# A change to a kernel

A Trainium2 kernel in Tile. Each change is traced through the code before it is run; then its result is given, and at the end why.

## The inputs

From the reference program:

~~~python
D_MODEL = 1024
BATCH = 1
SEQ = 256
DEPTH = 2
MIX_WIDTH = D_MODEL
MLA_HEADS = 8
MLA_V = (MIX_WIDTH // 2) // MLA_HEADS
MLA_NOPE = 64
MLA_ROPE = 32
MLA_Q_LORA = D_MODEL // 4
MLA_KV_LORA = D_MODEL // 8
FOX_HEADS = 8
FOX_HEAD_DIM = (MIX_WIDTH // 2) // FOX_HEADS
FOX_W = FOX_HEADS * FOX_HEAD_DIM
IN_SPLITS = (MLA_Q_LORA, MLA_KV_LORA, MLA_ROPE, FOX_W, FOX_W, FOX_W, FOX_HEADS)
IN_COLS = sum(IN_SPLITS)
Q_BLOCK = 128
ROPE_THETA = 10000.0
D_FF = D_MODEL * 7 // 2
N_EXPERTS = 8
TOP_K = 2
EPS = 1e-6
kernel_name = "hybrid_mla_fox_adaln_moe_trunk"
_drawn_inputs = setup_inputs
def setup_inputs(seed: int = 0) -> dict:
    key = jax.random.key(seed)
    ks = jax.random.split(key, 24)
    L, LD, LM = DEPTH, (DEPTH + 1) // 2, DEPTH // 2
    D, F, E = D_MODEL, D_FF, N_EXPERTS
    def nrm(k, shape, scale):
        return jax.random.normal(k, shape, jnp.float32) * scale
    def gain(k, shape):
        return 1.0 + 0.05 * jax.random.normal(k, shape, jnp.float32)
    positions = (jnp.arange(SEQ, dtype=jnp.int32)[None, :]
                 + jax.random.randint(ks[2], (BATCH, 1), 0, 1024, dtype=jnp.int32))
    return {
        "x": nrm(ks[0], (BATCH, SEQ, D), 1.0),
        "c": nrm(ks[1], (BATCH, D), 1.0),
        "positions": positions,
        "ada_w": nrm(ks[3], (L, D, 6 * D), 0.5 * D ** -0.5),
        "ada_b": nrm(ks[4], (L, 6 * D), 0.02),
        "attn_norm_g": gain(ks[5], (L, D)),
        "w_in": nrm(ks[6], (L, D, IN_COLS), D ** -0.5),
        "q_norm_g": gain(ks[7], (L, MLA_Q_LORA)),
        "w_uq": nrm(ks[8], (L, MLA_Q_LORA, MLA_HEADS * (MLA_NOPE + MLA_ROPE)), MLA_Q_LORA ** -0.5),
        "kv_norm_g": gain(ks[9], (L, MLA_KV_LORA)),
        "w_ukv": nrm(ks[10], (L, MLA_KV_LORA, MLA_HEADS * (MLA_NOPE + MLA_V)), MLA_KV_LORA ** -0.5),
        "fox_forget_b": jax.random.uniform(ks[11], (L, FOX_HEADS), jnp.float32, 1.0, 4.0),
        "mla_out_g": gain(ks[12], (L, MLA_HEADS * MLA_V)),
        "fox_out_g": gain(ks[13], (L, FOX_W)),
        "w_o": nrm(ks[14], (L, MIX_WIDTH, D), MIX_WIDTH ** -0.5),
        "ffn_norm_g": gain(ks[15], (L, D)),
        "dense_w_gate": nrm(ks[16], (LD, D, F), D ** -0.5),
        "dense_w_up": nrm(ks[17], (LD, D, F), D ** -0.5),
        "dense_w_down": nrm(ks[18], (LD, F, D), F ** -0.5),
        "router_w": nrm(ks[19], (LM, D, E), D ** -0.5),
        "moe_w_gate": nrm(ks[20], (LM, E, D, F), D ** -0.5),
        "moe_w_up": nrm(ks[21], (LM, E, D, F), D ** -0.5),
        "moe_w_down": nrm(ks[22], (LM, E, F, D), F ** -0.5),
        "final_norm_g": gain(ks[23], (D,)),
    }
def setup_inputs(seed=0):
    import zlib
    import numpy as np
    out = dict(_drawn_inputs(seed))
    spreads = {}
    factors = {'q_norm_g': 5.492, 'mla_out_g': 2.803, 'fox_out_g': 3.305}
    for name, (base, spread) in spreads.items():
        noise = np.random.default_rng([zlib.crc32(name.encode()), seed]).standard_normal(out[name].shape)
        drawn = base * np.exp(spread * noise) if base else spread * noise
        out[name] = __import__('jax').numpy.asarray(drawn.astype(out[name].dtype))
    for name, factor in factors.items():
        out[name] = (out[name] * factor).astype(out[name].dtype)
    return out
~~~

## The kernel

This version passes the check below. Parts that the changes do not touch are left out, as marked.

~~~python
import math
from collections import deque
from contextlib import ExitStack
from functools import partial
from itertools import islice
import numpy as np
import concourse.bass as bass
import concourse.tile as tile
from concourse import mybir
from concourse.bass import ds
from concourse._compat import with_exitstack
F32 = mybir.dt.float32
F32R = mybir.dt.float32r
BF16 = mybir.dt.bfloat16
I32 = mybir.dt.int32
U32 = mybir.dt.uint32
AF = mybir.ActivationFunctionType
ALU = mybir.AluOpType
AX = mybir.AxisListType
P = 128
D = 1024
KD = D // P
S = 256
NB = S // P
H = 8
HD = 64
ROPE = 32
FF = 3584
NF = FF // P
E = 8
CH = 7
FC = FF // CH
NFC = FC // P
DEPTH = 2
EPS = 1e-6
MLA_SCALE = 96.0 ** -0.5
FOX_SCALE = 0.125
NEG = -1.0e30
CAP = P
V_ADAB, V_ATTN, V_FFN, V_QN, V_KVN, V_OUT, V_FB = 0, 48, 56, 64, 66, 67, 75
V_LAYER = 76
C_ID, C_FREQ, C_PHASE, C_SIGN, C_TRI, C_ONES, C_MASK, C_IOTA = 0, 128, 129, 130, 132, 260, 388, 644
C_ALL = 772
RAW = 2048
RAW_BUFS = 8
SPLIT = 1024
GATES = (2, 5)
FIRST = (0, 0)
HELD = ((1, 2), (1, 5))
SPLIT_BUFS = 4
MORE_BUFS = 2
LAST = 2
NATURAL = ((0, 1), (2, 3), (4, 5), (6, 7))
PAIRS = ((0, 2), (1, 3), (4, 6), (5, 7))
AHEAD = (1, 2)
TWO_PI = 2.0 * math.pi
ROUND = 12582912.0
PI_IN = 3.1415925
def _two_pi_parts():
    a = np.float32(6.28125)
    b = np.float32(np.floor((TWO_PI - float(a)) * 2.0 ** 21) / 2.0 ** 21)
    c = np.float32(TWO_PI - float(a) - float(b))
    return float(a), float(b), float(c)
class Stream:
    def __init__(self, nc, sources, pieces, raw_pool, split_pool, fold):
        self.nc, self.sources, self.pieces = nc, sources, pieces
        self.raw_pool, self.split_pool, self.fold = raw_pool, split_pool, fold
        self.left = [0] * len(sources)
        for u, *_ in pieces:
            self.left[u] += 1
        self.raw, self.pool_of, self.bufs = {}, {}, RAW_BUFS
        self.loaded = self.oldest = self.next_prep = 0
        self.prepped = self.given = self.released = 0
        self.ready, self.late, self.late_by = [], [], 6
        self.turns, self.low_turns = ([(split_pool, tag, SPLIT_BUFS)] * SPLIT_BUFS for tag in ("whi", "wlo"))
        self.halves, self.held = [], {}
    def extend(self, raws, high=(), low=()):
        for place in raws:
            self.pool_of[self.loaded] = place
            self.bufs += 1
            self.load()
        self.turns += [(*place, 1) for place in high]
        self.low_turns += [(*place, 1) for place in low]
    def load(self, most=None):
        while self.oldest < len(self.sources) and not self.left[self.oldest]:
            self.raw.pop(self.oldest)
            self.oldest += 1
        while self.loaded < min(self.oldest + (most or self.bufs), len(self.sources)):
            src, n = self.sources[self.loaded]
            pool, tag = self.pool_of.setdefault(self.loaded, self.pool_of.get(self.loaded - self.bufs,
                                                                               (self.raw_pool, "raw")))
            t = pool.tile([P, RAW], F32, tag=tag, name=f"raw{self.loaded}")
            self.nc.sync.dma_start(t[:, :n], src)
            self.raw[self.loaded] = t
            self.loaded += 1
    def prep(self, lazy=False):
        u, o, what = self.pieces[self.next_prep]
        self.load()
        raw = self.raw[u][:, o:o + SPLIT]
        i = self.next_prep
        self.next_prep += 1
        if what is not None:
            done = self.fold(raw, *what)
            if done is not None and what[:2] in HELD:
                self.held[what[:2]] = done
            elif done is not None:
                self.late.append([done, self.late_by])
            self.used(u)
        else:
            hi = self.place(self.turns, f"w{i}")
            self.nc.scalar.activation(hi, raw, AF.Copy)
            if not lazy:
                self.rest(len(self.ready))
            self.ready.append([hi])
            self.halves.append((u, raw, self.ready[-1]))
            self.prepped += 1
    def place(self, turns, name):
        turns.append(turns.pop(0))
        pool, tag, bufs = turns[-1]
        return pool.tile([P, SPLIT], F32R, tag=tag, name=name, bufs=bufs)
    def rest(self, n=None):
        n = len(self.ready) if n is None else n
        while (len(self.ready) - len(self.halves) < n and
               self.prepped - len(self.halves) < self.released + len(self.low_turns)):
            u, raw, parts = self.halves.pop(0)
            parts.append(self.place(self.low_turns, "lo"))
            self.nc.vector.tensor_sub(parts[1], raw, parts[0].bitcast(F32))
            self.used(u)
    def used(self, u):
        self.left[u] -= 1
        self.load()
    def pump(self, most=None, need=0, lazy=False):
        n = 0
        while self.next_prep < len(self.pieces) and (most is None or n < most):
            if self.pieces[self.next_prep][2] is None:
                ahead = len(self.turns) - (self.prepped >= self.given + need)
                if self.prepped >= self.released + ahead:
                    break
            self.prep(lazy)
            n += 1
    def idle(self, most):
        self.released = self.given
        self.pump(most)
        self.settle()
    def settle(self, every=False):
        left = []
        for item in self.late:
            if every or item[1] <= 0:
                for put in item[0]() or ():
                    put()
            else:
                item[1] -= 1
                left.append(item)
        self.late = left
    def get(self, n=1):
        self.settle()
        self.released = self.given
        self.pump(need=n)
        self.rest(n)
        self.given += n
        got, self.ready = self.ready[:n], self.ready[n:]
        assert [len(parts) for parts in got] == [2] * n
        return got if n > 1 else got[0]
@with_exitstack
def trunk_kernel(ctx: ExitStack, tc: tile.TileContext, x, c, positions, w_early, w_moe, router_w,
                 vecs, ada_b, final_g, consts, out):
    nc = tc.nc
    keep = ctx.enter_context(tc.tile_pool(name="keep", bufs=1))
    raw_pool = ctx.enter_context(tc.tile_pool(name="raws", bufs=RAW_BUFS))
    split_pool = ctx.enter_context(tc.tile_pool(name="splits", bufs=SPLIT_BUFS))
    tiny = ctx.enter_context(tc.tile_pool(name="tiny", bufs=2))
    row_pool = ctx.enter_context(tc.tile_pool(name="rowp", bufs=1))
    acc_pool = ctx.enter_context(tc.tile_pool(name="accs", bufs=1))
    qkv_pool = ctx.enter_context(tc.tile_pool(name="qkv", bufs=1, reuse_waits="tile"))
    gate_end = ctx.enter_context(ExitStack())
    gate_pool = gate_end.enter_context(tc.tile_pool(name="gate", bufs=1))
    psum = ctx.enter_context(tc.tile_pool(name="psum", bufs=1, space=bass.MemoryType.PSUM))
    ctx.enter_context(tc.manual_schedule())
    def scratch(shape, dtype, name):
        return tiny.tile(shape, dtype, tag="w2", name=name, bufs=4)
    def bank(tag, shape, name):
        return psum.tile(shape, F32, tag=tag, name=name, bufs={"A": 4, "B": 2, "C": 2}[tag])
    c_sb = keep.tile([P, KD], F32, name="c_sb")
    c_line = acc_pool.tile([1, D], F32, tag="acc", name="c_line")
    cn = keep.tile([P, C_ALL], F32, name="cn")
    vc = keep.tile([P, DEPTH * V_LAYER], F32, name="vc")
    x_sb = keep.tile([P, NB, D], F32, name="x_sb")
    rw = keep.tile([P, KD * E + P - E], F32, name="rw")
    pos_i = keep.tile([P, S], I32, name="pos_i")
    mod = [keep.tile([P, 48], F32, name=f"mod{l}") for l in range(DEPTH)]
    rope_t = keep.tile([P, S], F32, name="rope_t")
    eps = keep.tile([P, 1], F32, name="eps")
    one = keep.tile([P, 1], F32, name="one")
# ... lines 194 to 206 left out
    def vec(l, at, n):
        return vc[:, l * V_LAYER + at:l * V_LAYER + at + n]
    rows = {}
    def row(src, name, pool, at=0, n=D):
        t = pool.tile([P, n], F32, name=name)
        nc.gpsimd.dma_start(t, bass.AP(tensor=src.tensor, offset=src.offset + at, ap=[[0, P], [1, n]]))
        return t
    c_act = keep.tile([P, KD], F32, name="c_act")
# ... lines 215 to 218 left out
    def fold(w, l, section, k):
# ... lines 220 to 226 left out
        if section not in GATES:
            nc.vector.tensor_tensor_reduce(out=w, in0=w, in1=c_row, scale=1.0,
                                           scalar=vec(l, V_ADAB + section * KD + k, 1), op0=ALU.mult,
                                           op1=ALU.add, accum_out=mod[l][:, section * KD + k:section * KD + k + 1])
            return None
        if k == 0:
            tag = "c_row" if (l, section) == HELD[-1] else "acc"
            accs[l, section] = acc_pool.tile([P, D], F32, tag=tag, name="acc")
            nc.vector.tensor_scalar(accs[l, section], w, c_act[:, k:k + 1], None, ALU.mult)
        else:
            acc = accs[l, section]
            nc.vector.scalar_tensor_tensor(acc, w, c_act[:, k:k + 1], acc, ALU.mult, ALU.add)
        if k < KD - 1:
            return None
        def done():
            def add(hf, ps):
                g = rows[l, section][:, hf * 512:hf * 512 + 512]
                nc.vector.tensor_add(g, g, ps)
            for hf in range(2):
                ps = bank(fold_bank[0], [P, 512], "ps_fold")
                nc.tensor.matmul(ps, ones, accs[l, section][:, hf * 512:hf * 512 + 512], start=True, stop=True)
                yield partial(add, hf, ps)
        return done
    sources, pieces = [], []
    def unit(src, parts):
        n = SPLIT * len(parts)
        sources.append((bass.AP(tensor=src[0].tensor, offset=src[0].offset + src[1], ap=[[n, P], [1, n]]), n))
        for i, y in enumerate(parts):
            place[y] = (len(sources) - 1, i * SPLIT)
        return P * n
    place = {}
    order = early_order()
    at = 0
    for parts in early_units():
        at += unit((w_early, at), parts)
    at = {}
# ... lines 263 to 272 left out
    for y in order:
        pieces.append((*place[y], y[1:] if y[0] == "ada" else None))
    ws = Stream(nc, sources, pieces, raw_pool, split_pool, fold)
    halves = (slice(0, 512), slice(512, 1024))
    def mm3(out_, lh, ll, rh, rl, start, stop):
        nc.tensor.matmul(out_, lh, rh, start=start, stop=False)
        nc.tensor.matmul(out_, lh, rl, start=False, stop=False)
        nc.tensor.matmul(out_, ll, rh, start=False, stop=stop)
    def square_sum(src, dst):
        j = scratch([P, 512], BF16, "junk")
        nc.scalar.activation(j, src, AF.Square, accum_out=dst)
    def row_r(ss, n, name, between=None):
        r = tiny.tile([P, 1], F32, name="r_" + name, bufs=4)
        part = eps
        for i in range(ss.shape[1] - 1):
            m = tiny.tile([P, 1], F32, name="rs_m", bufs=4)
            nc.vector.scalar_tensor_tensor(m, ss[:, i:i + 1], 1.0 / n, part, ALU.mult, ALU.add)
            part = m
        if between:
            between()
        nc.scalar.activation(r, ss[:, -1:], AF.Ln, scale=1.0 / n, bias=part)
        nc.scalar.activation(r, r, AF.Exp, scale=-0.5)
        return r
    def diag(r):
        dg = tiny.tile([P, P], F32, name="diag", bufs=4)
        nc.vector.tensor_scalar(dg, ident, r, None, ALU.mult)
        return dg
    def turned(src, b, dg, ps, pairs=NATURAL):
        for pair in pairs[:len(ps)]:
            for k in pair:
                nc.tensor.matmul(ps[k // 2][:, k % 2, b * P:(b + 1) * P], src[:, b, k * P:(k + 1) * P], dg,
                                 start=True, stop=True)
    def turned_x():
        ps = [bank(tag, [P, 2, S], "ps_nt") for tag in "CCBB"]
        for b in range(NB):
            ss = tiny.tile([P, 2], F32, name="ss", bufs=4)
            for hf in range(2):
                square_sum(x_sb[:, b, hf * 512:hf * 512 + 512], ss[:, hf:hf + 1])
            turned(x_sb, b, diag(row_r(ss, D, "x")), ps)
        return ps
    def scale_of(l, at_g, section, pool, name):
        a = pool.tile([P, KD], F32, name=name)
        nc.vector.scalar_tensor_tensor(a, mod[l][:, section * 8:section * 8 + 8], 1.0,
                                       vec(l, at_g, KD), ALU.add, ALU.mult)
        return a
    def split(hi, lo, src):
        nc.scalar.activation(hi, src, AF.Copy)
        nc.vector.tensor_sub(lo, src, hi.bitcast(F32))
# ... lines 321 to 335 left out
    def first_modulated_T(ps, hi, lo, steps):
        a = tiny.tile([P, KD], F32, name="a_col")
# ... lines 338 to 352 left out
    def close(l, section, acc, parts, n, table=None, spare=None, pairs=PAIRS, early=0):
        ps = [bank(tag, [P, 2, S], "ps_nt") for tag in ("BCBC" if pairs is PAIRS else "BBCC")]
        rs, dg = [], []
        for b in range(NB):
            ss = tiny.tile([P, 2], F32, name="ss", bufs=4)
            for j in range(0 if b else early):
                for c in halves:
                    parts(j, b, c)
            for i, c in enumerate(halves):
                for j in range(0 if b else early, n):
                    parts(j, b, c)
                t = scratch([P, 512], F32, "gated")
                nc.vector.tensor_mul(t, acc[b][i], rows[l, section][:, c])
                nc.vector.tensor_add(x_sb[:, b, c], x_sb[:, b, c], t)
                square_sum(x_sb[:, b, c], ss[:, i:i + 1])
                if b and not i:
                    dg.append(diag(rs[0]))
            rs.append(row_r(ss, D, "x", ws.rest if b else None))
        dg.append(diag(rs[1]))
        if table:
            nc.scalar.preload_act_table_set(table)
        sums = ws.held.pop(spare)() if spare else iter(())
        bank_was, fold_bank[0] = fold_bank[0], "A"
        for b in range(NB):
            turned(x_sb, b, dg[b], ps, pairs)
            for put in islice(sums, 1):
                ws.late.append([partial(tuple, (put,)), 2])
        fold_bank[0] = bank_was
        return ps, rs
# ... lines 382 to 396 left out
    def column_products(hT_hi, hT_lo, ps):
        hi, lo = (x.rearrange("p (k m) -> p k m", k=KD) for x in ws.get())
        for k in range(KD):
            mm3(ps, hi[:, k], lo[:, k], hT_hi[:, k], hT_lo[:, k], k == 0, k == KD - 1)
# ... lines 401 to 417 left out
    def mixer(l, pool, ps_x, loads=None, steps=None):
        hT_hi = pool.tile([P, KD, S], F32R, tag="hi8", name="hT_hi")
        hT_lo = pool.tile([P, KD, S], F32R, tag="lo8", name="hT_lo")
# ... lines 421 to 424 left out
        def project(ps):
            column_products(hT_hi, hT_lo, ps)
            after()
        aside = []
        def after():
            ws.idle(2)
            for steps in aside:
                next(steps, None)
        ps_q = bank("A", [P, 2, S], "ps_q")
        ps_k = bank("A", [P, S], "ps_k")
        ps_g = bank("C", [P, S], "ps_g")
        low = [ps_q[:, 0], ps_k, ps_q[:, 1]]
        sq = pool.tile([P, 3, S], F32, tag="sq", name="sq", bufs=1)
        fq = qkv_pool.tile([P, H, S], F32, tag="q", name="fq")
        fk = qkv_pool.tile([P, H, S], F32, tag="k", name="fk")
        nc.gpsimd.memset(fq[64:96], 1.0)
        nc.gpsimd.memset(fk[64:96], 0.0)
        rot = pool.tile([P, S], F32, name="rot")
        cq_hi = pool.tile([P, 3, S], F32R, name="cq_hi")
        cq_lo = pool.tile([P, 3, S], F32R, name="cq_lo")
        def forget():
            def head_rows(name):
                return pool.tile([P, 3 * P], F32, tag="pr", name=name, bufs=3)[0:8, 0:S]
# ... lines 448 to 466 left out
        def norm_low_rank():
# ... lines 468 to 473 left out
            r = pool.tile([P, 2, S], F32, name="r_lr")
# ... lines 475 to 478 left out
            cf = pool.tile([P, 3, S], F32, tag="sq", name="cf", bufs=1)
            for m in range(3):
                nc.vector.scalar_tensor_tensor(cf[:, m], low[m],
                                               vec(l, V_QN + m, 1), r[:, m // 2], ALU.mult, ALU.mult)
            yield
            split(cq_hi, cq_lo, cf)
        first_products(hT_hi, hT_lo, (ps_g, low[0]), *(((range(KD - 1), (KD - 1,)), True) if steps else ()))
        after()
        aside.append(forget())
        for m in range(3):
            if m:
                project(low[m])
            else:
                after()
            nc.scalar.activation(sq[:, m], low[m], AF.Square)
        aside.append(norm_low_rank())
        for dst in (fq, fk):
# ... lines 496 to 502 left out
        sums = pool.tile([P, 2, NB, H], F32, name="sums")
        heads = [(1, h) for h in range(H)] + [(0, h) for h in range(H)]
        prob, probT, o_ps = {}, {}, {}
        def score(g, h):
# ... lines 507 to 510 left out
            sm = pool.tile([P, 3 * P], F32, name="sm", bufs=2)
            mx = tiny.tile([P, NB], F32, name="mx", bufs=3)
            pr = pool.tile([P, 3 * P], F32, tag="pr", name="pr", bufs=3)
# ... lines 514 to 520 left out
        v = qkv_pool.tile([P, 2, NB, 512], F32, tag="v", name="v")
# ... lines 522 to 537 left out
        def latent():
            nonlocal q, k
            ws.rest()
            q = qkv_pool.tile([P, H, S], F32, tag="q", name="q")
            k = qkv_pool.tile([P, H, S], F32, tag="k", name="k")
# ... lines 543 to 576 left out
        onT_hi = pool.tile([P, KD, S], F32R, tag="hi8", name="onT_hi")
        onT_lo = pool.tile([P, KD, S], F32R, tag="lo8", name="onT_lo")
        def turn(g, h):
            pr = prob.pop((g, h))
            ps = bank("B", [P, 3 * P], "ps_t")
            for i in range(3):
                nc.tensor.transpose(ps[:, i * P:(i + 1) * P], pr[:, i * P:(i + 1) * P], ident)
            pt = pool.tile([P, 3 * P], F32, name="pt", bufs=2)
            nc.scalar.activation(pt, ps, AF.Copy)
            probT[g, h] = pt
        def weigh(g, h):
            if h == 0:
                o_ps[g] = [bank("C", [P, 512], "ps_o") for _ in range(NB)]
            pt = probT.pop((g, h))
            d = slice(h * HD, min(h + 2, H) * HD)
            nc.tensor.matmul(o_ps[g][0][:, d], pt[:, 0:P], v[:, g, 0, d], start=True, stop=True)
            nc.tensor.matmul(o_ps[g][1][:, d], pt[:, P:2 * P], v[:, g, 0, d], start=True, stop=False)
            nc.tensor.matmul(o_ps[g][1][:, d], pt[:, 2 * P:], v[:, g, 1, d], start=False, stop=True)
        o_sb, o_dg = {}, {}
        def group_sums(g):
            rec = pool.tile([P, NB, H], F32, name="rec", bufs=2)
            nc.vector.reciprocal(rec, sums[:, g])
            o_sb[g] = pool.tile([P, NB, 512], F32, name="o_sb")
# ... lines 600 to 604 left out
            for b in range(NB):
                ss = tiny.tile([P, 1], F32, name="ss_o", bufs=4)
                square_sum(o_sb[g][:, b], ss)
                o_dg[g].append(diag(row_r(ss, 512, "o")))
        def group_T(g, between=None):
            ps = [bank("A" if g else "B", [P, 2, S], "ps_nt") for _ in range(2)]
            for b in range(NB):
                turned(o_sb[g], b, o_dg[g][b], ps)
            def high(kk, j):
                i = 4 * g + 2 * kk + j
                nc.scalar.activation(onT_hi[:, i], ps[kk][:, j], AF.Copy, scale=vec(l, V_OUT + i, 1))
            def low(kk, j):
                i = 4 * g + 2 * kk + j
                nc.vector.scalar_tensor_tensor(onT_lo[:, i], ps[kk][:, j], vec(l, V_OUT + i, 1),
                                               onT_hi[:, i].bitcast(F32), ALU.mult, ALU.subtract)
            for kk in range(2):
                for j in range(2):
                    high(kk, j)
                for j in range(2):
                    low(kk, j)
                    if between and not kk + j:
                        between()
        acc = []
        def out_part(kd, w, b, c, start, stop):
            hi, lo = w
            t = slice(b * P, (b + 1) * P)
            mm3(acc[b][c.start // 512], onT_hi[:, kd, t], onT_lo[:, kd, t], hi[:, c], lo[:, c], start, stop)
        def out_first(kd):
            if not acc:
                acc.extend([bank("A", [P, 512], "ps_w") for _ in range(2)] for _ in range(NB))
            w = ws.get()
            for b in range(NB):
                for hf in range(2):
                    out_part(kd, w, b, halves[hf], kd == 4, False)
        n = len(heads)
        for i in range(len(AHEAD), n + 3):
# ... lines 641 to 648 left out
            if i >= 3:
# ... lines 650 to 652 left out
                if l and i == n + 2:
                    ws.extend([(qkv_pool, "v")])
            if l and i == n - 1:
                ws.extend([(qkv_pool, "q"), (qkv_pool, "k")])
            if i == 13:
                group_T(1)
# ... lines 659 to 668 left out
        ws.pump(2, need=2)
        return close(l, 2, acc, lambda i, b, c: out_part(4 - LAST + i, last[i], b, c, False, i == LAST - 1), LAST,
                     "silu_and_others" if l == 0 else None, pairs=NATURAL if l else PAIRS)
    def dense(l, pool, ps_x):
        hT_hi = pool.tile([P, KD, S], F32R, name="dT_hi")
        hT_lo = pool.tile([P, KD, S], F32R, name="dT_lo")
        modulated_T(l, V_FFN, 4, 3, ps_x, hT_hi, hT_lo)
        acc = [[bank("A", [P, 512], "ps_d") for _ in range(2)] for _ in range(NB)]
        fold_bank[0] = "C"
        gs = {}
        def down(j, w, b, c):
            t = slice(b * P, (b + 1) * P)
            mm3(acc[b][c.start // 512], gs[j][0][:, t], gs[j][1][:, t], w[0][:, c], w[1][:, c], j == 0, j == NF - 1)
        for j in range(NF):
            if j:
# ... lines 684 to 700 left out
            s = pool.tile([P, S], F32, name="silu", bufs=2)
            nc.scalar.activation(s, ps[0], AF.Silu)
            nc.vector.tensor_mul(s, s, ps[1])
            g_hi = pool.tile([P, S], F32R, name="dg_hi", bufs=LAST + 1)
            g_lo = pool.tile([P, S], F32R, name="dg_lo", bufs=LAST + 1)
# ... lines 706 to 709 left out
        ws.pump(1, need=2)
        nc.scalar.preload_act_table_set("natural_log_exp_and_others")
        fold_bank[0] = "B"
        return close(l, 5, acc, lambda i, b, c: down(NF - LAST + i, last[i], b, c), LAST, spare=(1, 2), early=LAST - 1)
    def experts(l, outer, ps_x, rs):
        a = scale_of(l, V_FFN, 4, outer, "a_moe")
        xn = [outer.tile([P, NB, D], BF16, name=f"xn{i}") for i in range(3)]
        ident16 = outer.tile([P, P], BF16, name="ident16")
        tri16 = outer.tile([P, P], BF16, name="tri16")
        ones16 = outer.tile([P, P], BF16, name="ones16")
        for dst, src in ((ident16, ident), (tri16, tri), (ones16, ones)):
            nc.gpsimd.tensor_copy(dst, src)
        posm = outer.tile([P, NB, E], F32, name="posm")
        gates = outer.tile([P, NB, E], F32, name="gates")
        most = outer.tile([P, 1], I32, name="most")
        def shift_col(k):
            return mod[l][:, 24 + k:25 + k]
        back, xe = {}, {}
        def pick(e):
            pk = outer.tile([P, NB, CAP], BF16, name="pick")
            for b in range(NB):
                nc.vector.tensor_scalar(pk[:, b], iota, posm[:, b, e:e + 1], None, ALU.is_equal)
            xe[e] = []
            yield pk
            ps = bank("B", [P, S], "ps_b")
            for b in range(NB):
                nc.tensor.matmul(ps[:, b * P:(b + 1) * P], pk[:, b], ident16, start=True, stop=True)
            bt = outer.tile([P, S], F32R if e + 1 < E else F32, tag="back", name="back", bufs=2)
            nc.scalar.activation(bt, ps, AF.Copy)
            back[e] = bt
            yield pk
        with tc.tile_pool(name="route", bufs=1, reuse_waits="tile") as pool:
            hT = pool.tile([P, KD, S], F32, name="rT")
            rest = [pool.tile([P, D], F32, name="rest", bufs=2) for _ in range(NB)]
            nc.scalar.activation(xn[0][:, 0], x_sb[:, 0], AF.Copy, scale=rs[0])
            for k in range(KD):
                if k % 4 < 2:
                    nc.vector.tensor_scalar(hT[:, k], ps_x[k // 2][:, k % 2], a[:, k:k + 1],
                                            shift_col(k), ALU.mult, ALU.add)
                else:
                    nc.scalar.activation(hT[:, k], ps_x[k // 2][:, k % 2], AF.Identity,
                                         scale=a[:, k:k + 1], bias=shift_col(k))
            nc.scalar.activation(xn[0][:, 1], x_sb[:, 1], AF.Copy, scale=rs[1])
            for b in range(NB):
                nc.vector.scalar_tensor_tensor(rest[b], x_sb[:, b], rs[b], xn[0][:, b], ALU.mult,
                                               ALU.subtract)
                nc.scalar.activation(xn[1][:, b], rest[b], AF.Copy)
            ps = bank("A", [P, NB, P], "ps_r")
            for b in range(NB):
                for k in range(KD):
                    nc.tensor.matmul(ps[:, b], hT[:, k, b * P:(b + 1) * P], rw[:, k * E:k * E + P],
                                     start=(k == 0), stop=(k == KD - 1))
            fold_bank[0] = "C"
            puts = list(ws.held.pop((l, 5))())
            lg = pool.tile([P, NB, E], F32, name="lg")
            top = pool.tile([P, NB, E], F32, name="top")
            ix = pool.tile([P, NB, E], U32, name="ix")
            ixf = pool.tile([P, NB, 2], F32, name="ixf")
            w = outer.tile([P, 4, NB], F32, name="w")
            oh = outer.tile([P, 2, NB, E], F32, name="oh")
            sel = pool.tile([P, NB, E], BF16, name="sel")
            nc.vector.tensor_copy(lg, ps[:, :, 0:E])
            for b in range(NB):
                nc.vector.max_with_indices(top[:, b], ix[:, b], lg[:, b])
            nc.vector.tensor_copy(ixf, ix[:, :, 0:2])
            nc.vector.tensor_sub(w[:, 0], top[:, :, 1], top[:, :, 0])
            nc.scalar.activation(w[:, 1], w[:, 0], AF.Exp)
            nc.scalar.preload_act_table_set("silu_and_others")
            ws.released = ws.given
            ws.pump(1, lazy=True)
            for j in range(2):
                nc.vector.tensor_tensor(oh[:, j], iota[:, None, 0:E].to_broadcast([P, NB, E]),
                                        ixf[:, :, j:j + 1].to_broadcast([P, NB, E]), ALU.is_equal)
            nc.vector.tensor_add(sel, oh[:, 0], oh[:, 1])
            ps_p = bank("A", [P, 3, E], "ps_p")
            nc.tensor.matmul(ps_p[:, 0], tri16, sel[:, 0], start=True, stop=True)
            nc.tensor.matmul(ps_p[:, 1], ones16, sel[:, 0], start=True, stop=False)
            nc.tensor.matmul(ps_p[:, 1], tri16, sel[:, 1], start=False, stop=True)
            nc.tensor.matmul(ps_p[:, 2], ones16, sel[:, 0], start=True, stop=False)
            nc.tensor.matmul(ps_p[:, 2], ones16, sel[:, 1], start=False, stop=True)
            nc.vector.tensor_reduce(most, ps_p[:, 2], axis=AX.X, op=ALU.max)
            nc.vector.scalar_tensor_tensor(posm, ps_p[:, 0:2], 1.0, sel, ALU.add, ALU.mult)
            nc.vector.tensor_scalar(posm, posm, -1.0, None, ALU.add)
            picked = pick(0)
            pk = next(picked)
            def gating():
                nc.vector.tensor_scalar(w[:, 2], w[:, 1], 1.0, None, ALU.add)
                nc.vector.reciprocal(w[:, 2], w[:, 2])
                nc.vector.tensor_mul(w[:, 3], w[:, 1], w[:, 2])
                of = outer.tile([P, 2, NB, E], F32, name="of")
                for j in range(2):
                    nc.vector.tensor_tensor(of[:, j], oh[:, j],
                                            w[:, 2 + j, :, None].to_broadcast([P, NB, E]), ALU.mult)
                nc.vector.tensor_add(gates, of[:, 0], of[:, 1])
            overflow(l, hT, posm, gating, gates, most, [put.args[-1] for put in puts])
            ws.pump(2, lazy=True)
            for c in range(0, D, 256):
                if c == 512:
                    ws.rest(2)
                for b in range(NB):
                    nc.vector.tensor_sub(xn[2][:, b, c:c + 256], rest[b][:, c:c + 256], xn[1][:, b, c:c + 256])
        with tc.tile_pool(name="moe", bufs=1, reuse_waits="tile") as pool:
            def gather(e, pk):
                for k0 in range(0, KD, 2):
                    hi = pool.tile([P, 2, CAP], F32R, name=f"xe_hi{k0}")
                    lo = pool.tile([P, 2, CAP], F32R, name=f"xe_lo{k0}")
                    ps = bank("B", [P, 2, CAP], "ps_g")
                    for j in range(2):
                        n = 0
                        for part in xn:
                            for b in range(NB):
                                nc.tensor.matmul(ps[:, j], part[:, b, (k0 + j) * P:(k0 + j + 1) * P],
                                                 pk[:, b], start=(n == 0), stop=(n == 5))
                                n += 1
                    hf = scratch([P, 2, CAP], F32, "hf")
                    for j in range(2):
                        k = k0 + j
                        nc.scalar.activation(hf[:, j], ps[:, j], AF.Identity, scale=a[:, k:k + 1],
                                             bias=shift_col(k))
                    split(hi, lo, hf)
                    xe[e] += [(hi[:, j], lo[:, j]) for j in range(2)]
                    yield
            def wide(e, ps):
                for k in range(KD):
                    xe_hi, xe_lo = xe[e][k]
                    c = halves[k % 2]
                    if k % 2 == 0:
                        hi, lo = ws.get()
                    for lh, w in ((xe_hi, hi), (xe_hi, lo), (xe_lo, hi)):
                        nc.tensor.matmul(ps, lh, w[:, c], start=(k == 0 and lh is xe_hi and w is hi),
                                         stop=(k == KD - 1 and lh is xe_lo))
                    yield k
            y_ps, jobs = {}, deque()
            def step():
                job = jobs.popleft() if jobs else None
                if job is not None:
                    job()
            def turn(pend):
                e, ch, act = pend
                g = []
                yield e, ch, g
                if (e, ch) == (E - 1, CH - 1):
                    groups = [(f, f + 2, [pool.tile([P, 2, CAP], F32R, name=f"xe_{w}{f}")
                                          for w in ("hi", "lo")]) for f in range(0, NFC, 2)]
                else:
                    groups = [(0, NFC, [pool.tile([P, NFC, CAP], F32R, name=f"g_{w}") for w in ("hi", "lo")])]
                for f0, f1, (hi, lo) in groups:
                    n = f1 - f0
                    ps = bank("B", [P, n, P], "ps_gt")
                    for i in range(n):
                        nc.tensor.transpose(ps[:, i], act[:, (f0 + i) * P:(f0 + i + 1) * P], ident)
                    split(hi[:, :n], lo[:, :n], ps)
                    g += [(hi[:, i], lo[:, i]) for i in range(n)]
                    yield
            def down(pend):
                e, ch, g = pend
                if ch == 0:
                    y_ps[e] = [bank("C", [P, 512], "ps_y") for _ in range(2)]
                for f in range(NFC):
                    hi, lo = ws.get()
                    g_hi, g_lo = g[f]
                    last = ch == CH - 1 and f == NFC - 1
                    steps = [(hf, lh, w) for lh, w in ((g_hi, hi), (g_hi, lo), (g_lo, hi)) for hf in range(2)]
                    if last:
                        steps.sort(key=lambda s: s[0])
                    for hf, lh, w in steps:
                        nc.tensor.matmul(y_ps[e][hf], lh, w[:, hf * 512:(hf + 1) * 512],
                                         start=(ch == 0 and f == 0 and lh is g_hi and w is hi),
                                         stop=(last and lh is g_lo))
                    yield f
                    step()
            def finish(e):
                bt = back.pop(e)
                y = {}
                def gated(hf):
                    y[hf] = [scratch([P, 512], F32, "yt")]
                    nc.vector.tensor_mul(y[hf][0], y_ps[e][hf], rows[l, 5][:, hf * 512:hf * 512 + 512])
                def high(hf):
                    y[hf].append(scratch([P, 512], F32R, "y_hi"))
                    nc.scalar.activation(y[hf][1], y[hf][0], AF.Copy)
                def low(hf):
                    y[hf].append(scratch([P, 512], F32R, "y_lo"))
                    nc.vector.tensor_sub(y[hf][2], y[hf][0], y[hf][1].bitcast(F32))
                def scatter(b, hf):
                    ps = bank("B", [P, 512], "ps_sc")
                    t = slice(b * P, (b + 1) * P)
                    nc.tensor.matmul(ps, bt[:, t], y[hf][1], start=True, stop=False)
                    nc.tensor.matmul(ps, bt[:, t], y[hf][2], start=False, stop=True)
                    xs = x_sb[:, b, hf * 512:hf * 512 + 512]
                    nc.vector.scalar_tensor_tensor(xs, ps, gates[:, b, e:e + 1], xs, ALU.mult, ALU.add)
                steps = [[partial(f, hf) for f in (gated, high, low)] +
                         [partial(scatter, b, hf) for b in range(NB)] for hf in range(2)]
                (g0, h0, l0, *s0), (g1, h1, l1, *s1) = steps
                return [job for part in ((g0, h0), (l0, g1), s0[:1], s0[1:], (h1,), (l1,), s1[:1], s1[1:])
                        for job in (*part, None)]
            def last_rows(e, fg):
# ... lines 906 to 911 left out
                for b in range(NB):
                    ss = tiny.tile([P, 2], F32, name="ss", bufs=4)
# ... lines 914 to 931 left out
            for e in range(E):
                for ch in range(CH):
# ... lines 934 to 941 left out
                    act = pool.tile([P, FC], F32, name="act")
# ... lines 943 to 956 left out
                    def product():
                        if parts:
                            c = parts.popleft()
                            nc.vector.tensor_mul(act[:, c], act[:, c], pu[:, c])
# ... lines 961 to 973 left out
                    if ch == 0 and e:
                        jobs.extend(finish(e - 1))
                    if ch == CH - 2 and e + 1 < E:
                        pk = next(picked)
# ... lines 978 to 982 left out
            fg = raw_pool.tile([P, RAW], F32, tag="raw", name="fg")[:, :D]
# ... lines 984 to 987 left out
    def overflow(l, hT, posm, gating, gates, most, late):
        n = nc.values_load(most[0:1, 0:1], min_val=0, max_val=S)
        with tc.If(n > CAP):
            gating()
            more = scratch([P, NB, E], F32, "more")
            nc.vector.scalar_tensor_tensor(more, posm, float(CAP), gates, ALU.is_ge, ALU.mult)
            wall = w_moe.rearrange("(e n) -> e n", e=E)
            def rows_of(e, o, n_):
                return wall[ds(e, 1), o:o + P * n_].rearrange("a (p n) -> p (a n)", p=P)
            with tc.For_i(0, E, 1) as e:
                acc = [[bank("A", [P, 512], "ps_oa") for _ in range(2)] for _ in range(NB)]
                for ch in range(CH):
                    src, o = {}, ch * MOE_CHUNK
                    for parts in moe_units(0, ch):
                        n_ = SPLIT * len(parts)
                        for i, y in enumerate(parts):
                            src[y[0], y[3]] = rows_of(e, o, n_)[:, i * SPLIT:(i + 1) * SPLIT]
                        o += P * n_
                    for f in range(NFC):
                        c = slice(f * P, (f + 1) * P)
                        ps = bank("B", [P, 2, S], "ps_og")
                        for i, g in enumerate("gu"):
                            w = acc_pool.tile([P, KD, P], F32, tag=("c_row", "acc")[i], name=f"o{g}")
                            for k in range(KD):
                                nc.sync.dma_start(w[:, k], src[g, k // 2][:, halves[k % 2]][:, c])
                            for k in range(KD):
                                nc.tensor.matmul(ps[:, i], w[:, k], hT[:, k], start=(k == 0),
                                                 stop=(k == KD - 1))
                        s = scratch([P, S], F32, "osilu")
                        nc.scalar.activation(s, ps[:, 0], AF.Silu)
                        nc.vector.tensor_mul(s, s, ps[:, 1])
                        w = acc_pool.tile([P, D], F32, tag="c_row", name="od")
                        nc.sync.dma_start(w, src["d", f])
                        for hf in range(2):
                            for b in range(NB):
                                nc.tensor.matmul(acc[b][hf], s[:, b * P:(b + 1) * P],
                                                 w[:, hf * 512:(hf + 1) * 512],
                                                 start=(ch == 0 and f == 0),
                                                 stop=(ch == CH - 1 and f == NFC - 1))
                for b in range(NB):
                    for hf in range(2):
                        t = scratch([P, 512], F32, "ogated")
                        nc.vector.tensor_add(t, late[hf], rows[l, 5][:, hf * 512:hf * 512 + 512])
                        nc.vector.tensor_mul(t, acc[b][hf], t)
                        xs = x_sb[:, b, hf * 512:hf * 512 + 512]
                        nc.vector.scalar_tensor_tensor(xs, t, more[:, b, ds(e, 1)], xs, ALU.mult,
                                                       ALU.add)
    def gate_row(l, section):
        pool = gate_pool if section == 2 else row_pool
        rows[l, section] = pool.tile([P, D], F32, tag=f"gate{section}", name=f"gate{section}_{l}")
        nc.sync.dma_start(rows[l, section],
                          bass.AP(tensor=ada_b.tensor, offset=ada_b.offset + l * 6 * D + section * D,
                                  ap=[[0, P], [1, D]]))
    nc.sync.dma_start(vc, vecs)
    ws.load(1)
    nc.sync.dma_start(x_sb, x.rearrange("(b p) d -> p b d", p=P))
    ws.load()
    c_row = acc_pool.tile([P, D], F32, name="c_row")
    c_wide = row_pool.tile([P, KD, P], F32, tag="gate5", name="c_wide")
    every = tiny.tile([1, P], F32, tag="diag", name="every", bufs=4)
    nc.gpsimd.memset(every, 1.0)
    nc.gpsimd.memset(c_wide, 0.0)
    nc.vector.tensor_copy(c_wide[:, :, 0:1], c_act.rearrange("p (k o) -> p k o", o=1))
    for hf in range(2):
        ps = bank("A", [P, 512], "ps_c")
        c = slice(hf * 512, hf * 512 + 512)
        nc.tensor.matmul(ps, every, c_line[:, c], start=True, stop=True)
        nc.scalar.activation(c_row[:, c], ps, AF.Copy)
    rope_table()
    nc.scalar.preload_act_table_set("natural_log_exp_and_others")
    ws.pump(2)
    ps_x = turned_x()
    def bring(n, rest):
        ws.pump(n)
        ws.rest()
        if rest:
            rest()
    def bring_last(rest):
        nc.sync.dma_start(cn[:, C_TRI:], consts[:, C_TRI:])
        rest()
        ws.pump(3)
    steps = [(2, partial(bring, n)) for n in (2, 4, 5)] + [(1, partial(bring, 2)), (1, bring_last)]
    def more_loads():
        nc.sync.dma_start(rw[:, :KD * E], router_w.rearrange("p k e -> p (k e)"))
        gate_row(0, 2)
        gate_row(0, 5)
    with tc.tile_pool(name="mix0", bufs=1, reuse_waits="tile") as pool:
        ps_x, _ = mixer(0, pool, ps_x, more_loads, steps)
    gate_row(1, 2)
    with tc.tile_pool(name="ffn0", bufs=1, reuse_waits="tile") as pool:
        ps_x, _ = dense(0, pool, ps_x)
    gate_row(1, 5)
    with tc.tile_pool(name="mix1", bufs=1, reuse_waits="tile") as pool:
        ps_x, rs = mixer(1, pool, ps_x)
    gate_end.close()
    more_raws = ctx.enter_context(tc.tile_pool(name="raws2", bufs=MORE_BUFS, reuse_waits="tile"))
    ws.extend([(more_raws, "raw")] * MORE_BUFS, [(acc_pool, "c_row")], [(acc_pool, "acc")])
    with tc.tile_pool(name="ffn1", bufs=1, reuse_waits="tile") as outer:
        experts(1, outer, ps_x, rs)
def woven(pieces, folds):
    out, n = [], 0
    for i, x in enumerate(pieces):
        out.append(x)
        upto = (i + 1) * len(folds) // len(pieces)
        out += folds[n:upto]
        n = upto
    return out
def ada(l, *sections):
    return [("ada", l, s, k) for s in sections for k in range(KD)]
def early_order():
    order = [("ada", 0, s, k) for k in range(KD) for s in (1, 0)]
    order[14:] = [("ada", 0, 0, KD - 1), ("in", 0, 0, 0), ("ada", 0, 1, KD - 1)]
    order.insert(10, ("in", 0, 0, 3))
    for l in range(DEPTH):
        into = [("in", l, u, m) for u, m in [(0, 3)] + [(u, m) for u in range(4) for m in range(3 + (u > 0))]]
        into = [y for y in into if y not in order]
        low = [("uq", l, 0), ("uq", l, 1), ("ukv", l)]
        wo = [("wo", l, k) for k in (4, 5, 6, 7, 0, 1, 2, 3)]
        if l == 0:
            order += into[:2] + woven(into[2:], ada(0, 4) + ada(0, 3)[:2]) + low + ada(0, 2) + wo[:4] + ada(0, 3)[2:] + wo[4:]
            ffn = []
            for j in range(NF):
                ffn += [("dg", j), ("du", j)]
                if 0 < j < NF - LAST + 1:
                    ffn.append(("dd", j - 1))
            order += woven(ffn, ada(0, 5) + ada(1, 2, 4, 1, 0, 3))
            order += [("dd", NF - LAST + i) for i in range(LAST)]
        else:
            order += into[:4] + woven(into[4:], ada(1, 5)) + low + wo
    return order
def early_units():
    units, half = [], {}
    alone = (("ukv", 0), ("ukv", 1), ("in", 0, 0, 3), ("in", 0, 0, 0), ("ada", 0, 0, KD - 1), ("ada", 0, 1, KD - 1))
    for x in early_order():
        kind = x[0] == "ada"
        if x in alone:
            units.append([x])
        elif kind in half:
            half.pop(kind).append(x)
        else:
            units.append([x])
            half[kind] = units[-1]
    return units
def moe_units(e, ch):
    g, u = ([(w, e, ch, k) for k in range(KD // 2)] for w in "gu")
    d = [("d", e, ch, f) for f in range(NFC)]
    return [w[i:i + 2] for w in (g, u, d) for i in range(0, len(w), 2)]
def moe_order():
    order, prev = [], []
    for e in range(E):
        for ch in range(CH):
            order += [(w, e, ch, k) for w in "gu" for k in range(KD // 2)] + prev
            prev = [("d", e, ch, f) for f in range(NFC)]
    return order + prev
MOE_CHUNK = P * (2 * KD * FC + NFC * D)
def lay_out(inputs):
    f = {k: np.asarray(v) for k, v in inputs.items()}
    def stationary(w):
        k, n = w.shape
        return w.reshape(k // P, P, n // P, P).transpose(2, 1, 0, 3)
    def moving(w):
        k, n = w.shape
        return w.reshape(k // P, P, n)
    part = {}
    for l in range(DEPTH):
        a = f["ada_w"][l].reshape(P, KD, 6, D)
        for _, _, s, k in ada(l, *range(6)):
            part["ada", l, s, k] = (a[:, k, s] if s in GATES else
                                    a[:, :, s, k * P:(k + 1) * P] if (l, s) == FIRST else
                                    a[:, :, s, k * P:(k + 1) * P].transpose(2, 0, 1).reshape(P, D))
        w = f["w_in"][l]
        kr = w[:, 384:416]
        misc = np.concatenate([w[:, 1952:1960], np.zeros((D, 56), w.dtype), kr, kr[:, 16:], kr[:, :16]], 1)
        for u, x in enumerate((np.concatenate([w[:, :384], misc], 1), w[:, 416:928], w[:, 928:1440])):
            for m, y in enumerate(stationary(x)):
# ... lines 1163 to 1185 left out
    def joined(units):
        return np.concatenate([np.concatenate([part[x].reshape(P, -1) for x in u], 1).reshape(-1)
                               for u in units])
    w_early = joined(early_units())
    w_moe = joined([u for e in range(E) for ch in range(CH) for u in moe_units(e, ch)])
    def col(a):
        return a.reshape(-1, P).T
# ... lines 1193 to 1209 left out
    cn[64:, C_FREQ] = np.tile(freq, 4)
# ... lines 1211 to 1219 left out
def kernel(**inputs):
# ... lines 1221 to 1225 left out
    for name, a in lay_out(inputs).items():
        a = np.ascontiguousarray(a)
        arrays[f"in_{name}_dram"] = a
        args.append(nc.dram_tensor(f"in_{name}_dram", a.shape, mybir.dt.from_np(a.dtype),
                                   kind="ExternalInput").ap())
    args.append(nc.dram_tensor("out_0_dram", (S, D), F32, kind="ExternalOutput").ap())
# ... lines 1232 to 1236 left out
~~~

## The check

Each version is built for the chip and then run in the instruction-level simulator with its race detector on. The run must end, and the outputs must be finite and agree with the reference within bounds. A version can fail by a data race, a semaphore race, a deadlock, NaN or inf, wrong values, a read of memory that it has not written, or a refusal by the build. The simulator fills memory that was never written with NaN and refuses most reads of bytes that still belong to an earlier tile. Tile gives a tile its slot at its first write; tiles of one tag take their slots in the order in which the code first writes them, while other ready work may be reordered; a deadlock over slots is found when the kernel is built. The race detector takes semaphore waits and drains, with what follows from them, as order. Queue order serves between TensorE's matmuls and transposes, except in the row-tile case below; on another engine it does not order a compute instruction's write after an earlier compute instruction's read, whatever the distance. It also counts as data races, when nothing orders them, two engines on one PSUM bank and 32-partition quadrant, reads included; two matmuls from different row tiles of one tiling mode into one bank and quadrant; and two Pool instructions in which different Q7 cores both read or both write the same 16 partitions, the cores being counted from each operand's start partition. A wait on an engine's compute instruction covers its earlier compute instructions. Most reads of SBUF or PSUM bytes last written under another tensor's name are refused, padding included.

## Change 1, to the kernel above

~~~diff
--- before.py
+++ after.py
@@ -48,7 +48,7 @@
 FIRST = (0, 0)
 HELD = ((1, 2), (1, 5))
 SPLIT_BUFS = 4
-MORE_BUFS = 2
+MORE_BUFS = 1
 LAST = 2
 NATURAL = ((0, 1), (2, 3), (4, 5), (6, 7))
 PAIRS = ((0, 2), (1, 3), (4, 6), (5, 7))
@@ -1081,7 +1081,8 @@
         ps_x, rs = mixer(1, pool, ps_x)
     gate_end.close()
     more_raws = ctx.enter_context(tc.tile_pool(name="raws2", bufs=MORE_BUFS, reuse_waits="tile"))
-    ws.extend([(more_raws, "raw")] * MORE_BUFS, [(acc_pool, "c_row")], [(acc_pool, "acc")])
+    ms = ctx.enter_context(tc.tile_pool(name="ms", bufs=1, reuse_waits="tile"))
+    ws.extend([(more_raws, "raw")] * MORE_BUFS, [(ms, "s1"), (acc_pool, "c_row"), (acc_pool, "acc")])
     with tc.tile_pool(name="ffn1", bufs=1, reuse_waits="tile") as outer:
         experts(1, outer, ps_x, rs)
 def woven(pieces, folds):
~~~

### Trace

1. Hunks.
 - `MORE_BUFS = 1`: pool `raws2` drops from two 8 KiB slots to one, and `ws.bufs` grows by one fewer.
 - A new pool `ms` appears, bufs 1, whose only tag is `s1`.
 - `ws.extend` now appends three high places, `ms/s1`, `c_row` and `acc`, and no low place. Previously `c_row` was high and `acc` was low. PSUM, shapes and explicit semaphores are untouched.

2. Space. `raws2` loses 8192 bytes per partition. `ms` adds SPLIT * 4 = 4096. The total falls by 4096, and a [P, SPLIT] F32R tile is 4096 bytes, the same as the [P, D] F32 tiles of `c_row` and `acc`. Space closes.

3. Raw ring. Does one extra place break the rotation? `self.pool_of[self.loaded] = place; self.bufs += 1; self.load()` gives index L the new pool. Then L+1 looks up `self.loaded - self.bufs`, which is the oldest live index, so the period is 12 (8, then v, q, k, then this one). Each pool reappears only after its earlier index has left the window. This closes.

4. Low halves. `low_turns` stays at four `wlo`. Can `get` meet a piece without its low half? In `get`, `released = given`. If `ready[0]` lacks a low, the lows issued equal `released`, which is below `released + 4`, so `rest(1)` issues it. The assert holds.

5. `c_row` and `acc` against `overflow`, which writes both. Could a split tile sit there across the conditional block? `place` does `turns.append(turns.pop(0))` and uses `turns[-1]`. The new entries were appended at the end, so the first four places after `extend` are all `whi`. Only `ws.pump(1, lazy=True)` runs before `overflow`, so neither tag is taken there. `accs[1, 5]` is read by `list(ws.held.pop((l, 5))())` earlier, and `accs[1, 2]` in `close` of `dense`. No conflict arises here.

6. The same rotation raises a second question: does the bound in `pump` still match the slots? The bound is `released + ahead`, with `ahead = len(self.turns) - (self.prepped >= self.given + need)`. `len(turns)` is now 7, yet until four places have gone by, only the four `whi` slots are handed out.

7. State at `extend`. Let G be the number of weight pieces given when mixer 1 has taken its last `wo`. The gets for `last` are in lines left out. The printed `LAST = 2` and `last[i]` suggest one `get(2)` or two single gets, so `released` is G-2 or G-1. `ws.pump(2, need=2)` with four turns stops at G+2 either way: at G+1, `ahead` is 4 and one more is allowed. At G+2, `ahead` is 3, and G+2 >= G-2+3 or G-1+3. So pieces G and G+1, the first MoE pieces, already hold two `whi` slots.

8. Old code from there, five turns. `released = G`, and `pump(1, lazy=True)` writes piece G+2. `pump(2, lazy=True)` has the bound G+4 and writes only G+3. Live `whi` tiles are G to G+3, exactly four. The first `get` preps nothing more. The second has `released = G+1` and writes G+4 into the slot of G, whose matmuls are already emitted. That is sound.

9. New code, seven turns, `ahead` 6. `pump(1)` writes G+2 (first place, `whi`). `pump(2)` has the bound G+6: G+3 takes the second place (`whi`, fourth slot) and G+4 the third place, again `whi`. The slots hold G, G+1, G+2 and G+3. Not one has been given, and `ms/s1` would come only at G+6.

10. Who would free a slot? Piece G is read by the matmuls of `wide`, after `hi, lo = ws.get()`, in the later `moe` block. The write of G+4 is `self.nc.scalar.activation(hi, raw, AF.Copy)`, emitted earlier on ScalarE. `wide` needs `xe[e]`, made in `gather` by `nc.scalar.activation(hf[:, j], ...)` and `split`, ScalarE instructions written after the blocked copy. The Trainium skill's PSUM page states that ScalarE's queue is strict FIFO. `tc.manual_schedule()` is entered, so the written order is taken as the issue order. Copy G+4 waits for the matmuls of G. Those wait for `xe`, which waits behind copy G+4. The cycle is closed.

11. Does it depend on the unseen count? With only one piece ahead at `extend`, G+1 to G+4 would be `whi`, and G makes five. The first `get` pumps to G+6 before piece G is used, so a fifth `whi` tile is asked for again; whether that closes a cycle rests on how much of `gather` is written before that `get`. Step 7 counts two ahead, and the printed `ws.pump(2, need=2)` preps at least one.

12. Remaining place: `ms/s1` lies over closed mixer 1 bytes, under `reuse_waits="tile"`, and its first write is the copy itself. No fault there.

13. Forecast: the fault met first is the slot cycle on `whi` at piece G+4, expected when the kernel is built. The residual doubt is whether the builder could move `gather` ahead of the blocked copy. No race or wrong value ranks above it.

Verdict before the run: it deadlocks (chance of passing: 9 in 100).

### Result

The version deadlocked.

~~~text
DeadlockException: Deadlock detected!
Tile raw133_6831 (needed by I-6832, InstDMACopy from kernel.py::93) is waiting for a slot of tag 'raw' of pool 'raws' (bufs=8); all of that tag's slots are held by raw121_4619, raw122_4673, raw123_4794, raw124_4938, raw127_5172, raw129_5232, raw130_5284, raw131_5352.
Tile w238_6765 (needed by I-6766, InstActivation from kernel.py::111) is waiting for a slot of tag 'whi' of pool 'splits' (bufs=4); all of that tag's slots are held by w234_5280, w235_5286, w236_5458, w237_6763.
Tile ps_b_6819 (needed by I-6820, InstMatmult from kernel.py::736) is waiting for a slot of tag 'B' of pool 'psum' (bufs=2); all of that tag's slots are held by ps_g_6781, ps_g_6801.
If the tiles on a line above must be live at the same time, raise bufs= for their tag or give some of them another tag.
  line 1233, in kernel: with _tile.TileContext(nc) as tc:
~~~

## Trying a fix

Steps 9 and 10 found it: copy w238_6765 is G+4, and w234, w235, w236 and w237 hold the four `whi` slots. The waits of `raw133_6831` and `ps_b_6819` likely follow. A repair must hand out the added places first, in `extend`, since `pump` counts them at once; low places likewise.

~~~diff
--- before.py
+++ after.py
@@ -80,6 +80,6 @@
             self.bufs += 1
             self.load()
-        self.turns += [(*place, 1) for place in high]
-        self.low_turns += [(*place, 1) for place in low]
+        self.turns[:0] = [(*place, 1) for place in high]
+        self.low_turns[:0] = [(*place, 1) for place in low]
     def load(self, most=None):
         while self.oldest < len(self.sources) and not self.left[self.oldest]:
~~~

G+2 takes `ms/s1` before `overflow`; G+3 and G+4 take `c_row` and `acc` after it, so its own tiles there stay free. G+5 and G+6 fill the two free `whi` slots, and G+7 meets G's slot only once `released` is G+2. Space is unchanged. The risks are left-out users of `acc_pool`, and raws kept longer while highs run ahead of four `wlo` slots; both look small. Chance of passing: 85 in 100.

The patched version passed the check.

The pass confirms that handing out `ms/s1`, `c_row` and `acc` first cures the fault. All of the change is kept and no order is added beyond slot waits, though the patched version was not run on a chip. The `low_turns` line was not exercised, since no caller passes a low place now; it mends the same slip there. The pass does not show that the `raw133` and `ps_b` waits followed from the first fault. The small risk given to users of `acc_pool` rested on left-out lines. The try's "must" is too strong: a `pump` that counted an added place only once it came up should also keep a fifth `whi` tile from being asked for, though that was not run.

## Why change 1 failed

Where the written order is the issue order and the readers of the held tiles wait for work written behind the next copy, a bound taken from the length of a rotation is sound only if the pieces that it allows to be held at once, those already prepared included, never ask more tiles of a tag than the tag has slots. The rule comes from `place` and `pump`.

Before the change five turns made `ahead` 4 at this point, so no fifth `whi` tile was asked for until a `get` had raised `released`.

On a chip. The build stops while the instructions are being ordered, so no program exists and nothing reaches a chip.

The trace in hindsight. Step 9 decided it, and the message names the same four holders and the same waiting tile.

Step 3 is false in a detail, "(8, then v, q, k, then this one)": `q` and `k` are extended at `i == n - 1`, and `v` at `i == n + 2`. Its "oldest live index" is wrong too: `load` runs only while `self.loaded` is below `self.oldest + self.bufs`, so `self.loaded - self.bufs` is an index already below `self.oldest`. The period of 12 stands, and the message fits it: raw133 goes back to `raws`, the pool of raw121.

Step 7 rested on left-out gets and read two pieces ahead from `LAST` and `ws.pump(2, need=2)`. The close numbers of the holders w234_5280 and w235_5286, well before w236_5458, fit that; the one-piece case of step 11 did not occur. Step 10 took written order as issue order, and the reported deadlock closes that doubt.

The first run named no second fault, and the patched version showed none. Step 5 still matters to the repair: only one place is taken before `overflow`, so with `ms/s1` first, `c_row` and `acc` stay free for it.

To carry over. When places are added to a rotating list whose length sets how far work may run ahead, replay the rotation from its present position. Count the tiles that the old tag must hold before the first new place comes up, including tiles already prepared.
